# A change to a kernel

A Trainium2 kernel in Tile for eight cores. Each change is traced through the code before it is run; then its result is given, and at the end why.

## The inputs

From the reference program:

~~~python
D_MODEL = 1024
BATCH = 1
SEQ = 256
DEPTH = 1
HEAD_DIM = 64
RWKV_HEADS = 8
RWKV_WIDTH = RWKV_HEADS * HEAD_DIM
DECAY_LORA = 64
AAA_LORA = 64
GATE_LORA = 128
RWKV_PROJ_WIDTH = 3 * RWKV_WIDTH + DECAY_LORA + AAA_LORA + GATE_LORA
GN_EPS = 64e-5
MOBA_HEADS = 8
MOBA_WIDTH = MOBA_HEADS * HEAD_DIM
MOBA_BLOCK = 256
MOBA_TOP_K = 3
MOBA_Q_CHUNK = 64
IN_WIDTH = RWKV_PROJ_WIDTH + 3 * MOBA_WIDTH + 2 * D_MODEL
N_EXPERTS = 32
EXPERT_TOP_K = 4
D_FF = D_MODEL
SWIGLU_LIMIT = 7.0
SWIGLU_ALPHA = 1.702
RMS_EPS = 1e-5
GATE_NEG = -1e30
kernel_name = "hybrid_rwkv7_moba_moe_adaln_block"
_drawn_inputs = setup_float32
def setup_float32(seed: int = 0) -> dict:
    key = jax.random.key(0)
    ks = jax.random.split(key, 32)
    D, F, E = D_MODEL, D_FF, N_EXPERTS
    nrm = lambda k, shape, s: jax.random.normal(k, shape, jnp.float32) * s
    return {
        "x": nrm(ks[0], (BATCH, SEQ, D), 1.0),
        "c": nrm(ks[1], (BATCH, D), 1.0),
        "w_ada": nrm(ks[2], (D, 6 * D), D ** -0.5),
        "b_ada": nrm(ks[3], (6 * D,), 0.02),
        "norm1_g": 1.0 + nrm(ks[4], (D,), 0.02),
        "w_in": nrm(ks[5], (D, IN_WIDTH), D ** -0.5),
        "rwkv_mu": jax.random.uniform(ks[6], (RWKV_PROJ_WIDTH,), jnp.float32),
        "rwkv_w0": jax.random.uniform(ks[7], (RWKV_WIDTH,), jnp.float32, -6.0, -1.0),
        "rwkv_w2": nrm(ks[8], (DECAY_LORA, RWKV_WIDTH), 0.1 * DECAY_LORA ** -0.5),
        "rwkv_a0": nrm(ks[9], (RWKV_WIDTH,), 0.5),
        "rwkv_a2": nrm(ks[10], (AAA_LORA, RWKV_WIDTH), 0.1 * AAA_LORA ** -0.5),
        "rwkv_g2": nrm(ks[11], (GATE_LORA, RWKV_WIDTH), GATE_LORA ** -0.5),
        "rwkv_k_k": 0.85 + nrm(ks[12], (RWKV_WIDTH,), 0.02),
        "rwkv_k_a": 1.0 + nrm(ks[13], (RWKV_WIDTH,), 0.02),
        "rwkv_r_k": nrm(ks[14], (RWKV_HEADS, HEAD_DIM), 0.1),
        "rwkv_ln_w": 1.0 + nrm(ks[15], (RWKV_WIDTH,), 0.02),
        "rwkv_ln_b": nrm(ks[16], (RWKV_WIDTH,), 0.02),
        "w_branch_a": nrm(ks[17], (RWKV_WIDTH, D), RWKV_WIDTH ** -0.5),
        "w_branch_b": nrm(ks[18], (MOBA_WIDTH, D), MOBA_WIDTH ** -0.5),
        "w_out": nrm(ks[19], (D, D), D ** -0.5),
        "norm2_g": 1.0 + nrm(ks[20], (D,), 0.02),
        "router_w": nrm(ks[21], (D, E), D ** -0.5),
        "router_b": nrm(ks[22], (E,), 0.01),
        "exp_w_gate": nrm(ks[23], (E, D, F), D ** -0.5),
        "exp_b_gate": nrm(ks[24], (E, F), 0.02),
        "exp_w_up": nrm(ks[25], (E, D, F), D ** -0.5),
        "exp_b_up": nrm(ks[26], (E, F), 0.02),
        "exp_w_down": nrm(ks[27], (E, F, D), F ** -0.5),
        "exp_b_down": nrm(ks[28], (E, D), 0.02),
        "normf_g": 1.0 + nrm(ks[29], (D,), 0.02),
    }
def setup_float32(seed=0):
    import zlib
    import numpy as np
    out = dict(_drawn_inputs(seed))
    spreads = {}
    factors = {'rwkv_w2': 3.357,
     'rwkv_ln_w': 10.514,
     'rwkv_ln_b': 11.446,
     'router_b': 9.14,
     'exp_b_gate': 8.0,
     'exp_b_up': 21.741,
     'exp_b_down': 8.0,
     'normf_g': 26.751,
     'norm2_g': 4.015}
    for name, (base, spread) in spreads.items():
        noise = np.random.default_rng([zlib.crc32(name.encode()), seed]).standard_normal(out[name].shape)
        drawn = base * np.exp(spread * noise) if base else spread * noise
        out[name] = __import__('jax').numpy.asarray(drawn.astype(out[name].dtype))
    for name, factor in factors.items():
        out[name] = (out[name] * factor).astype(out[name].dtype)
    return out
def setup_inputs():
    return {k: jnp.asarray(v).astype(jnp.bfloat16) for k, v in setup_float32(0).items()}
~~~

## The kernel

This version passes the check below. Parts that the changes do not touch are left out, as marked.

~~~python
import math
from concourse import mybir
import concourse.bass as bass
AX = ("core_a", "core_b", "hbm")
BF = mybir.dt.bfloat16
F32 = mybir.dt.float32
OP = mybir.AluOpType
ACTF = mybir.ActivationFunctionType
AXL = mybir.AxisListType
CAP = 96
C2 = 80
RING = 24
WA, WB = 1, 2
EXTRA = 5
DEPTH = 3
GATE1, GATE2, GATE3 = 11, 12, 14
NEG = -1.0e30
RD = mybir.dt.float32r
FH = mybir.dt.float16
def input_shard_spec():
    return {
        "w_ada": (None, AX),
# ... lines 23 to 33 left out
        "w_branch_a": (None, AX),
        "w_branch_b": (None, AX),
        "w_out": (None, AX),
        "exp_w_gate": (AX, None, None),
        "exp_b_gate": (AX, None),
# ... lines 39 to 44 left out
def kernel(tc, ins, outs):
    nc = tc.nc
    out = outs[0]
    ENG = mybir.EngineType
    SYNC = mybir.DependencyInfo(mybir.DependencyClass.Sync, mybir.DependencyReason.DATA)
    V, S, G, T = nc.vector, nc.scalar, nc.gpsimd, nc.tensor
# ... lines 51 to 55 left out
    ):
        cnt = [0]
        cur = [ap_]
        def sb(shape, dt, name=None, pool=None):
            cnt[0] += 1
            return (pool or cur[0]).tile(shape, dt, name=name or f"t{cnt[0]}")
        def ps(shape=(128, 512), dt=F32):
            cnt[0] += 1
            return pp.tile(list(shape), dt, name=f"p{cnt[0]}", tag="bank")
# ... lines 65 to 71 left out
        pb = [sb([128, 8, 128], BF, f"pb{i}") for i in range(2)]
        fin = [sb([128, 8, 128], BF, f"fin{i}") for i in range(2)]
        fst = [sb([128, 8, 2], F32, f"fst{i}") for i in range(2)]
        with tc.collective(
            replica_groups=[list(range(8))],
            shared_outs=[t[:] for t in (mod_all, y_all, *m_all, st_all, xs_all, *pb, *fin, *fst)],
            sems=14,
        ) as cc:
            def gather(i, dst, src):
                inc = cc.remote_dma_broadcast_einops(
                    dst, src, remote_sem=cc.sems[i], repeat="R p f -> S p R f"
                )
                cc.wait_inc(cc.sems[i], inc, acquire=[dst])
# ... lines 85 to 92 left out
            def after(op, prev):
                tc.add_manual_dep(op.ins, prev.ins.name, SYNC, reason="order")
                return op
            def load(dst, src, depth=DEPTH):
                d = nc.sync.dma_start(out=dst, in_=src)
                if len(chain) >= depth:
                    tc.add_manual_dep(d.ins, chain[-depth].ins.name, SYNC, reason="pace")
                chain.append(d)
                return d
            dum = sb([1, 2], F32, "dum", cp)
            V.memset(dum[:], 0.0)
            S.activation(out=dum[:], in_=dum[:], func=ACTF.Tanh)
            w_ada = sb([128, 8, 768], BF, "w_ada")
            wa_src = ins["w_ada"].rearrange("(k p) f -> p k f", p=128)
            wz = sb([128, 512], BF, "wz", cp)
            V.memset(wz[:], 0.0)
            prow = sb([32, 128], BF, "prow")
            V.memset(prow[:], 0.0)
            x_sb = sb([128, 2, 1024], BF, "x_sb", early)
            small = lambda dst, src: nc.sync.dma_start(out=dst, in_=src)
            crow = sb([8, 128], BF, "crow")
            small(crow[:], ins["c"][0].rearrange("(k p) -> k p", p=128))
            load(w_ada[:, 0:2], wa_src[:, 0:2])
            small(prow[8:16], ins["norm1_g"].rearrange("(k p) -> k p", p=128))
            load(w_ada[:, 2:4], wa_src[:, 2:4])
            small(prow[16:22], ins["b_ada"].rearrange("(k p) -> k p", p=128))
            small(prow[22:30], ins["norm2_g"].rearrange("(k p) -> k p", p=128))
            load(w_ada[:, 4:6], wa_src[:, 4:6])
            load(w_ada[:, 6:8], wa_src[:, 6:8])
            for i in range(2):
                load(x_sb[:, i], ins["x"][0, i * 128 : (i + 1) * 128, :])
            w_in = sb([128, 8, 896], BF, "w_in", early)
            wi = ins["w_in"].rearrange("(k p) f -> p k f", p=128)
            def load_w(dcol, scol, n):
                return load(w_in[:, :, dcol : dcol + n], wi[:, :, scol], depth=DEPTH + 2)
            prb = sb([16, 128], BF, "prb", early)
            V.memset(prb[:], 0.0)
            mu3 = ins["rwkv_mu"][0:1536].rearrange("(j h f) -> h j f", j=3, h=8)
            load_w(384, slice(1536, 1792), 256)
            for j in (1, 0, 2):
                w_ld = load_w(j * 128, bass.ds(pid * 64 + j * 512, 64), 64)
                if j == 0:
                    wA_ld = w_ld
                load_w(j * 128 + 64, bass.ds(pid * 64 + (1792 + j * 512), 64), 64)
            rw = sb([128, 8, 32], BF, "rw", ap_)
            load(rw[:], ins["router_w"].rearrange("(k p) e -> p k e", p=128))
            for j in range(2):
                load_w(640 + j * 128, bass.ds(pid * 128 + (3328 + j * 1024), 128), 128)
            wbr = sb([128, 8, 128], BF, "wbr", ap_)
            load(wbr[0:64], ins["w_branch_a"].rearrange("(h c) d -> c h d", c=64))
            load(wbr[64:128], ins["w_branch_b"].rearrange("(h c) d -> c h d", c=64))
            w_out = sb([128, 8, 128], BF, "w_out", ap_)
            load(w_out[:], ins["w_out"].rearrange("(k p) d -> p k d", p=128))
            wq = {}
            wload = []
            order = [(nm, e) for e in range(4) for nm in ("exp_w_gate", "exp_w_up")]
            order += [("exp_w_down", e) for e in range(4)]
            order = [(nm, e, q) for nm, e in order for q in range(4)]
            def load_experts(i0, i1):
                for i in range(i0, i1):
                    nm, e, q = order[i]
                    src = ins[nm][e].rearrange("(k p) f -> p k f", p=128)
                    if RING <= i < RING + EXTRA:
                        t = sb([128, 2, 1024], BF)
                    else:
                        t = rp.tile([128, 2, 1024], BF, name=f"w_{nm[4:]}_{e}_{q}", tag="wr")
                    if i == len(order) - 1:
                        for cs in (slice(0, 512), slice(512, 1024)):
                            wload.append(load(t[:, :, cs], src[:, 2 * q : 2 * q + 2, cs]))
                    elif i in (GATE1, GATE2, GATE3):
                        half[i] = load(t[:, 0], src[:, 2 * q])
                        for g, op in gates:
                            if i > g:
                                after(half[i], op)
                        wload.append(load(t[:, 1], src[:, 2 * q + 1]))
                    else:
                        wload.append(load(t[:], src[:, 2 * q : 2 * q + 2, :], DEPTH + (i < 4)))
                    wq[nm[4:], e, q] = t
                    for g, op in gates:
                        if i >= g:
                            after(wload[i], op)
            gates = []
            half = {}
            load_experts(0, RING)
            ones = sb([128, 128], BF, "ones", cp)
            G.memset(ones[:], 1.0)
            zero = sb([128, 128], BF, "zero", cp)
            G.memset(zero[:], 0.0)
            def tri(dst, src, op, base, cm, pat, fill=0.0):
                G.affine_select(
                    out=dst, in_=src, pattern=pat, compare_op=op, fill=fill, base=base,
                    channel_multiplier=cm,
                )
            ident = sb([128, 128], BF, "ident", cp)
            tri(ident[:], ones[:], OP.is_equal, 0, 1, [[-1, 128]])
            nc.gpsimd.dma_start(out=prb[0:3, 0:64], in_=mu3[bass.ds(gpid, 1)].rearrange("a j f -> (a j) f"))
            nc.gpsimd.dma_start(out=prb[3:5], in_=ins["rwkv_mu"][1536:1792].rearrange("(j f) -> j f", j=2))
            for i, nm in enumerate(("rwkv_w0", "rwkv_a0", "rwkv_k_k", "rwkv_k_a")):
                nc.gpsimd.dma_start(out=prb[5 + i : 6 + i, 0:64], in_=ins[nm][:].unsqueeze(0))
            identh = sb([128, 128], FH, "identh", cp)
            V.tensor_copy(out=identh[:], in_=ident[:])
            identr = sb([128, 128], RD, "identr", cp)
            V.tensor_copy(out=identr[:], in_=ident[:])
            nid = sb([64, 64], BF, "nid", cp)
            V.tensor_scalar(out=nid[:], in0=ident[0:64, 0:64], scalar1=-1.0, scalar2=None, op0=OP.mult)
# ... lines 198 to 205 left out
            tri(sl[:], ones[:], OP.is_gt, 0, 1, [[-1, 128]])
            def blockdiag(dst, src, b):
                nb = 128 // b
                d3 = dst.rearrange("p (n c) -> p n c", n=nb)
                s3 = src.rearrange("p (n c) -> p n c", n=nb)
                tri(d3, s3, OP.is_ge, 0, 1, [[-b, nb], [0, b]])
                tri(d3, d3, OP.is_ge, b - 1, -1, [[b, nb], [0, b]])
# ... lines 213 to 231 left out
            G.memset(onesf[:], 1.0)
            pw_ = ps()
            def warm(n, w=512, prev=None):
                for j in range(n):
                    op = T.matmul(pw_[:, 0:w], ident[:], wz[:, 0:w], start=True, stop=True)
                    if prev is not None:
                        after(op, prev)
            pcr = ps((128, 8), BF)
            T.transpose(pcr[:], crow[:], ident[0:8, 0:8])
            c_sb = pcr[:]
            th0 = sb([128, 8], F32)
            th0_op = S.activation(out=th0[:], in_=c_sb, func=ACTF.Tanh, scale=0.5)
            sc2 = sb([128, 8], F32)
            V.scalar_tensor_tensor(out=sc2[:], in0=th0[:], scalar=1.0, in1=c_sb, op0=OP.add, op1=OP.mult)
# ... lines 246 to 250 left out
            for k in range(8):
# ... lines 252 to 262 left out
                if k in (1, 3, 5, 7):
                    warm(2 if k < 7 else 9)
            mod = sb([128, 6], F32)
            V.tensor_reduce(out=mod[:], in_=pm[:, 0:12].rearrange("p (b h) -> p b h", h=2), axis=AXL.X, op=OP.add)
            mod_op = V.tensor_tensor(out=mod[:], in0=mod[:], in1=b_ada, op=OP.add)
            gather(0, mod_all[:], mod[:])
            after(wA_ld, mod_op)
            ts_ops = []
            def rstd_of(dst, ss, n, eps, eng=None):
                ts_ops.append(V.tensor_scalar(out=dst, in0=ss, scalar1=1.0 / n, scalar2=eps, op0=OP.mult, op1=OP.add))
                return G.tensor_tensor(out=dst, in0=dst, in1=nhalf[:, 0 : dst.shape[1]], op=OP.pow)
            ss1 = sb([128, 2], F32)
# ... lines 275 to 283 left out
            rs1_op = after(rstd_of(rs1[:], ss1[:], 1024.0, 1e-5), mod_op)
            gsmall = lambda dst, src: after(nc.gpsimd.dma_start(out=dst, in_=src), rs1_op)
            lw = sb([128, 64], BF, "lw", early)
            gsmall(lw[0:64], ins["rwkv_w2"][:, :])
# ... lines 288 to 334 left out
            pop = {}
            def proj(j, prev=None):
                p = ps((128, 258))
                for k in range(8):
                    op = T.matmul(p[:], w_in[:, k, j * 128 : (j + 1) * 128], hT[:, k], start=(k == 0), stop=(k == 7))
                    if k == 0 and prev is not None:
                        after(op, prev)
                pop[j] = op
                return p
            def shift(p, j, dt=RD, prev=None):
                q = mid.tile([128, 256], F32, name="q", bufs=2)
                o = sb([128, 256], dt)
                q_op = S.activation(out=q[:], in_=p[:, 2:258], func=ACTF.Identity, scale=omu[:, j : j + 1])
                s_op = V.scalar_tensor_tensor(out=o[:], in0=p[:, 1:257], scalar=prm[:, j : j + 1], in1=q[:], op0=OP.mult,
                                              op1=OP.add)
                if prev is not None:
                    after(q_op, prev[0])
                    after(s_op, prev[1])
                return o
# ... lines 354 to 363 left out
            qA = mid.tile([128, 256], F32, name="q", bufs=2)
# ... lines 365 to 416 left out
            AR = sb([64, 2, 2, 128], RD)
# ... lines 418 to 435 left out
            tb = sb([128, 256], F32, "tb", ap_)
            S.activation(out=tb[:], in_=pG[:, 2:258], func=ACTF.Tanh, scale=0.5)
            pMs, pNs, X0, No, MT = [], [], [], [], []
            for c in range(2):
# ... lines 440 to 443 left out
                T.matmul(pN[:], AR[:, c, 0], bt[:, c], start=True, stop=True)
                pMs.append(pM)
                pNs.append(pN)
            for c in range(2):
                pM_op = T.matmul(pMs[c][:, 1], kt[:, c], AR[:, c].rearrange("p a t -> p (a t)"), start=True, stop=True)
            for c in range(2):
                x0 = mid.tile([128, 3, 128], FH, name="xnl", bufs=4)
                V.tensor_tensor(out=x0[:, 0], in0=pMs[c][:, 0, 0:128], in1=mxn[:, 0], op=OP.mult)
                nx_op = V.tensor_tensor(out=x0[:, 1], in0=pNs[c][:], in1=mxn[:, 1], op=OP.mult)
                after(G.tensor_tensor(out=x0[:, 2], in0=x0[:, 0], in1=ident[:], op=OP.add), ar1_op)
                X0.append(x0)
            for c in range(2):
                nf = sb([128, 128], F32)
                S.activation(out=nf[:], in_=pNs[c][:], func=ACTF.Copy)
                no = sb([128, 128], FH)
                G.tensor_tensor(out=no[:], in0=nf[:], in1=loff[:], op=OP.mult)
                No.append(no)
            def evac(c, dst, src):
                if c == 0:
                    return V.tensor_copy(out=dst, in_=src)
                return S.activation(out=dst, in_=src, func=ACTF.Copy)
            mm = lambda o, l, r_: T.matmul(o, l, r_, start=True, stop=True)
            def mmacc(o, base, l, r_):
                T.matmul(o, ident[:], base, start=True, stop=False)
                return T.matmul(o, l, r_, start=False, stop=True)
            eop = {}
            def rnd(fn, w, name):
                outs_ = []
                for c in range(2):
                    wc = w[c] if isinstance(w, tuple) else w
                    p = ps((128, wc))
                    fn(c, p)
                    o = mid.tile([128, 384], FH, name=name, bufs=4)
                    eop[len(eop)] = evac(c, o[:, 0:wc], p[:])
                    outs_.append(o)
                return outs_
            P0, P1, P2 = slice(0, 128), slice(128, 256), slice(256, 384)
            X0 = [x[:].rearrange("p a t -> p (a t)") for x in X0]
            def sq(A, c, p):
                mm(p[:, P0], A[c][:, P1], A[c][:, P0])
                return mm(p[:, P1], A[c][:, P0], A[c][:, P1])
            pes = []
            A1 = rnd(lambda c, p: pes.append(sq(X0, c, p)), 256, "xnl")
            a1_pe = pes[-1]
            rk = sb([64, 256], RD)
# ... lines 489 to 496 left out
            vt = sb([128, 2, 128], FH, "vt")
            S.activation(out=vt[:], in_=pv[:], func=ACTF.Copy)
            vr = lambda c: vt[:, c, 0:64]
            lng = sb([128, 2, 64], F32)
            c2g = sb([128, 2, 64], F32)
            pbk = ps((128, 2, 64))
            after(mm(pbk[:, 0], bt[:, 0], identr[0:64, 0:64]), a1_pe)
            mm(pbk[:, 1], kt[:, 0], identr[0:64, 0:64])
            bkT = sb([128, 2, 64], BF)
            S.activation(out=bkT[:], in_=pbk[:], func=ACTF.Copy)
            def lev2(c, p):
                mmacc(p[:, P2], X0[c][:, P2], A1[c][:, P1], X0[c][:, P2])
                sq(A1, c, p)
            A2 = rnd(lev2, 384, "xnl")
            def lev3(c, p):
                mmacc(p[:, P0], A2[c][:, P2], A2[c][:, P1], A2[c][:, P2])
                mm(p[:, P1], A2[c][:, P0], A2[c][:, P1])
            A3 = rnd(lev3, 256, "xnl")
            for c in range(2):
# ... lines 516 to 518 left out
                after(mt_op, eop[2 + 2 * c])
                MT.append(mt)
            Dt = rnd(lambda c, p: mmacc(p[:], A3[c][:, P0], A3[c][:, P1], A3[c][:, P0]), 128, "xnl")
            mx = sb([128, 2], F32)
            mx_ops = [V.reduce_max(out=mx[:, 0:1], in_=pS[:, 0:128], axis=AXL.X),
                      V.reduce_max(out=mx[:, 1:2], in_=pS[:, 128:384], axis=AXL.X)]
            nmx = sb([128, 2], F32)
            V.tensor_scalar(out=nmx[:], in0=mx[:], scalar1=-0.125, scalar2=None, op0=OP.mult)
# ... lines 527 to 529 left out
            sm = sb([128, 2], F32)
            S.activation(out=ex[:, 0:128], in_=pS[:, 0:128], func=ACTF.Exp, scale=0.125, bias=nmx[:, 0:1], accum_out=sm[:, 0:1])
            S.activation(out=ex[:, 128:384], in_=pS[:, 128:384], func=ACTF.Exp, scale=0.125, bias=nmx[:, 1:2], accum_out=sm[:, 1:2])
            rsm = sb([128, 2], F32)
            V.reciprocal(out=rsm[:], in_=sm[:])
# ... lines 535 to 537 left out
            Z = []
            for c in range(2):
# ... lines 540 to 543 left out
                z = sb([128, 128], FH)
                z_op = S.activation(out=z[:, 0 : 64 + 64 * c], in_=pz[:, 0 : 64 + 64 * c], func=ACTF.Copy)
                Z.append(z)
            U_op = z_op
            zw = (64, 128)
            ZW = (slice(256, 320), slice(256, 384))
            def lev5(c, p):
                mm(p[:, P0], No[c][:], Dt[c][:, P0])
                mm(p[:, P1], Dt[c][:, P0], No[c][:])
                mm(p[:, ZW[c]], Dt[c][:, P0], Z[c][:, 0 : zw[c]])
            B1 = rnd(lev5, (320, 384), "xnl")
            def lev6(c, p):
                mmacc(p[:, ZW[c]], B1[c][:, ZW[c]], B1[c][:, P0], B1[c][:, ZW[c]])
                sq(B1, c, p)
            B2 = rnd(lev6, (320, 384), "xnl")
            plr = ps((128, 260))
            after(T.matmul(plr[:, 0:256], ones[0:1, :], lnr[:, 0:256], start=True, stop=True), eop[9])
            after(T.matmul(plr[0:64, 256:260], lnr[:, 256:320], ones[0:1, 0:4], start=True, stop=True), eop[9])
            lnn = sb([128, 256], BF, "lnn", ap_)
            after(V.tensor_copy(out=lnn[:], in_=plr[:, 0:256]), eop[10])
            lnw, lnb, nfg = lnn[:, 0:64], lnn[:, 64:128], lnn[:, 128:256]
            rkw = sb([64, 2], RD)
            after(V.tensor_copy(out=rkw[:], in_=plr[0:64, 256:258]), eop[10])
            pP = ps((128, 3, 128), FH)
            for j in range(3):
                T.transpose(pP[:, j], pr[:, j * 128 : (j + 1) * 128], identh[:])
            pT = sb([128, 3, 128], FH)
            S.activation(out=pT[:], in_=pP[:], func=ACTF.Copy)
            VS = (slice(128, 192), slice(128, 256))
            l7_pe = []
            def lev7(c, p):
                mmacc(p[:, VS[c]], B2[c][:, ZW[c]], B2[c][:, P0], B2[c][:, ZW[c]])
                l7_pe.append(mm(p[:, P0], B2[c][:, P1], B2[c][:, P0]))
            B3 = rnd(lev7, (192, 256), "xnl")
            xg = shift(pE, 4, F32, (ex_op, eop[8]))
            sg = sb([128, 256], F32)
            S.activation(out=sg[:], in_=xg[:], func=ACTF.Tanh, scale=0.5)
            sgb = sb([128, 256], FH)
            G.tensor_scalar(out=sgb[:], in0=sg[:], scalar1=0.5, scalar2=0.5, op0=OP.mult, op1=OP.add)
            pgb = ps((128, 2, 66))
            for c in range(2):
                pgb_op = T.matmul(pgb[:, c, 0:64], sgb[:, c * 128 : (c + 1) * 128], g2w[:], start=True, stop=True)
                after(pgb_op, l7_pe[-1])
                T.matmul(pgb[:, c, 64:66], rk[:, c * 128 : (c + 1) * 128], rkw[:], start=True, stop=True)
            gbt = sb([128, 2, 66], F32)
            S.activation(out=gbt[:], in_=pgb[:], func=ACTF.Copy)
            u_pe = []
            U = rnd(lambda c, p: u_pe.append(mmacc(p[:], B3[c][:, VS[c]], B3[c][:, P0], B3[c][:, VS[c]])), zw, "xnl")
            pO = ps((128, 256))
            po_ops = [T.matmul(pO[64:128, 0:128], vt[:, 0, 64:128], pT[:, 0], start=True, stop=True)]
            po_ops.append(T.matmul(pO[64:128, 128:256], vt[:, 0, 64:128], pT[:, 1], start=True, stop=False))
            T.matmul(pO[64:128, 128:256], vt[:, 1, 64:128], pT[:, 2], start=False, stop=True)
            YP = sb([128, 256], FH, "YP")
            for op in po_ops:
                after(op, u_pe[-1])
            S.activation(out=YP[64:128], in_=pO[64:128], func=ACTF.Copy)
            gather(1, yb_all, YP[64:128])
            gb_ = gbt[:, :, 0:64]
            G.tensor_tensor(out=lng[:], in0=gb_, in1=lnw.unsqueeze(1).broadcast_to([128, 2, 64]), op=OP.mult)
            for c in range(2):
                after(V.scalar_tensor_tensor(out=c2g[:, c], in0=vr(c), scalar=gbt[:, c, 64:65], in1=lnb, op0=OP.mult,
                                             op1=OP.add), eop[14])
            G.tensor_tensor(out=c2g[:], in0=c2g[:], in1=gb_, op=OP.mult)
            pst = ps((64, 64))
            T.matmul(pst[:], bkT[:, 1], vr(0), start=True, stop=False)
            T.matmul(pst[:], bkT[:, 0], U[0][:, 0:64], start=False, stop=True)
            st = sb([64, 64], FH)
            V.tensor_scalar(out=st[:], in0=pst[:], scalar1=dsc[:], scalar2=None, op0=OP.mult)
            pq = ps((64, 128))
            mm(pq[:], U[1][:, 64:128], MT[1][:, 0])
            qs = sb([64, 128], FH)
            V.tensor_tensor(out=qs[:], in0=pq[:], in1=ASt[:, 1], op=OP.add)
            pys, yns = [], []
            rv2 = sb([128, 2], F32)
            for c in range(2):
                py = ps((128, 64))
                T.matmul(py[:], MT[c][:, 2], vr(c), start=True, stop=False)
                T.matmul(py[:], MT[c][:, 0], U[c][:, 0:64], start=False, stop=(c == 0))
                if c == 1:
                    py_op = T.matmul(py[:], qs[:], st[:], start=False, stop=True)
                pys.append(py)
            ba = sb([128, 2, 2], F32)
            for c in range(2):
                bs = sb([128, 6], F32)
                V.bn_stats(out=bs[:], in_=pys[c][:])
                V.bn_aggr(out=ba[:, c], in_=bs[:])
            rv_op = V.tensor_scalar(out=rv2[:], in0=ba[:, :, 1], scalar1=64e-5, scalar2=None, op0=OP.add)
            G.tensor_tensor(out=rv2[:], in0=rv2[:], in1=nhalf[:], op=OP.pow)
            for c in range(2):
                yn = sb([128, 64], F32)
                after(V.scalar_tensor_tensor(out=yn[:], in0=pys[c][:], scalar=ba[:, c, 0:1], in1=lng[:, c], op0=OP.subtract,
                                             op1=OP.mult), rv_op)
                yns.append(yn)
            for c in range(2):
                ya = sb([128, 64], FH)
                V.scalar_tensor_tensor(out=ya[:], in0=yns[c][:], scalar=rv2[:, c : c + 1], in1=c2g[:, c], op0=OP.mult, op1=OP.add)
                pyt = ps((64, 128), FH)
                pyt_op = T.transpose(pyt[:], ya[:], identh[:])
                yp_op = V.tensor_copy(out=YP[0:64, c * 128 : (c + 1) * 128], in_=pyt[:])
                gather(11 + c, ya_all[c], YP[0:64, c * 128 : (c + 1) * 128])
            xsl = sb([128, 2, 128], BF, "xsl", ap_)
            after(V.tensor_copy(out=xsl[:], in_=x_sb[:, :, bass.ds(vpid * 128, 128)]), U_op)
# ... lines 646 to 648 left out
            xTs = sb([128, 256], BF, "xTs", ap_)
            S.activation(out=xTs[:], in_=pxt[:].rearrange("p i f -> p (i f)"), func=ACTF.Copy)
            pbt = ps((128, 64), BF)
            after(T.transpose(pbt[:], bgu[:], ident[0:64, 0:64]), pyt_op)
# ... lines 653 to 668 left out
            after(rwo_op, U_op)
            warm(WA, prev=pyt_op)
            after(half[GATE1], yp_op)
            after(half[GATE2], yp_op)
            for d in wload[GATE1:]:
                after(d, yp_op)
            gates.append((GATE1, yp_op))
            mid_g.__exit__(None, None, None)
            early_g.__exit__(None, None, None)
# ... lines 678 to 682 left out
            for h in range(8):
                T.matmul(pbB[:], wbr[64:128, h], yb_all[:, h], start=(h == 0), stop=(h == 7))
            mB = sb([128, 256], FH)
            V.scalar_tensor_tensor(out=mB[:], in0=tb[:], scalar=1.0, in1=pbB[:], op0=OP.add, op1=OP.mult)
            for c in range(2):
                ts_ = slice(c * 128, (c + 1) * 128)
                pbA = ps((128, 128))
                for h in range(8):
                    pbB_op = T.matmul(pbA[:], wbr[0:64, h], ya_all[c][:, h], start=(h == 0), stop=(h == 7))
                mA = sb([128, 128], FH)
                V.scalar_tensor_tensor(out=mA[:], in0=ta[:, ts_], scalar=1.0, in1=pbA[:], op0=OP.add, op1=OP.mult)
# ... lines 694 to 700 left out
            gg = sb([128, 2, 128], F32, "gg", ap_)
            S.activation(out=gg[:], in_=pg1[:], func=ACTF.Copy)
            g1bc, g2c = gg[:, 0], gg[:, 1]
            g2bc = sb([128, 1024], F32, "g2bc", ap_)
            for h in range(2):
                pg2 = ps()
                for k in range(4):
                    pg2_op = T.matmul(pg2[:, k * 128 : (k + 1) * 128],
                             mb[:, 16 + h * 4 + k : 17 + h * 4 + k].broadcast_to([128, 128]), ident[:], start=True, stop=True)
                    after(pg2_op, pbB_op)
                S.activation(out=g2bc[:, h * 512 : (h + 1) * 512], in_=pg2[:], func=ACTF.Copy)
            plb = ps((128, 32))
            for k in range(8):
                plb_op = T.matmul(plb[:], mb[:, k : k + 1].broadcast_to([128, 128]), rw[:, k], start=(k == 0), stop=False)
                after(plb_op, pbB_op)
            T.matmul(plb[:], ones[0:1, :], rb[:], start=False, stop=True)
            lbias = sb([128, 32], F32, "lbias", ap_)
            V.tensor_copy(out=lbias[:], in_=plb[:])
            warm(WB, prev=pg2_op)
            for d in wload[GATE2:]:
                after(d, mT_op)
            after(half[GATE3], mT_op)
            gates.append((GATE2, mT_op))
            x1T = sb([128, 256], RD)
            sqT = sb([128, 256], RD)
            pl = ps((128, 2, 34))
            pX = [ps((128, 128)) for _ in range(2)]
            for i in range(2):
                ts_ = slice(i * 128, (i + 1) * 128)
                pXT = ps((128, 128))
                for k in range(8):
                    pXT_op = T.matmul(pXT[:], w_out[:, k], m_all[i][:, k], start=(k == 0), stop=(k == 7))
                V.scalar_tensor_tensor(out=x1T[:, ts_], in0=pXT[:], scalar=own[:, 0:1], in1=xTs[:, ts_], op0=OP.mult,
                                       op1=OP.add)
                S.activation(out=sqT[:, ts_], in_=x1T[:, ts_].bitcast(F32), func=ACTF.Square)
            def resid(i, k0, k1, prev):
                for k in range(k0, k1):
                    op = T.matmul(pX[i][:], m_all[i][:, k], w_out[:, k], start=(k == 0), stop=(k == 7))
                    after(op, prev)
                return op
            def logits(i, prev):
                ts_ = slice(i * 128, (i + 1) * 128)
                op = T.matmul(pl[:, i, 0:32], x1T[:, ts_], rwo[:], start=True, stop=True)
                after(op, prev)
                op = T.matmul(pl[:, i, 32:34], sqT[:, ts_], onesr[:, 0:2], start=True, stop=True)
                return after(op, prev)
            px_op = logits(0, pXT_op)
            px_op = resid(0, 0, 5, px_op)
# ... lines 749 to 752 left out
            stt_op = V.tensor_copy(out=stt_[:].rearrange("p (i f) -> p i f", i=2), in_=pl[:, :, 0:33])
            warm(11, prev=pX_op)
            gather(3, st_all[:], stt_[:])
            for d in wload[GATE3:]:
                after(d, stt_op)
            x1 = sb([128, 2, 128], RD, "x1")
            xs = sb([128, 256], FH, "xs")
            for i in range(2):
# ... lines 761 to 794 left out
            gs0 = rot.tile([128, 2, CAP], BF, name="gs")
# ... lines 796 to 801 left out
            def dispatch(e):
                gs = gs0 if e == 0 else rot.tile([128, 2, CAP], BF, name="gs")
# ... lines 804 to 806 left out
                hs = rot.tile([128, 8, CAP], BF, name="hs")
# ... lines 808 to 843 left out
            for e in range(4):
# ... lines 845 to 848 left out
                gt = rot.tile([128, 8, CAP], BF, name="gt")
                th = rot.tile([128, 8, CAP], BF, name="th")
                uu = rot.tile([128, 8, CAP], BF, name="uu")
                hd = sb([128, 8, CAP], BF)
                for h in range(2):
# ... lines 854 to 856 left out
                    for nm in ("w_gate", "w_up"):
# ... lines 858 to 863 left out
                        for f in range(4):
# ... lines 865 to 868 left out
                            else:
                                S.activation(out=uu[:, h * 4 + f], in_=pg[:, f], func=ACTF.Identity, bias=bT[:, 32 + j : 33 + j])
                        if nm == "w_gate":
                            S.activation(out=th[:, fl], in_=gt[:, fl], func=ACTF.Tanh, scale=0.851)
                    V.scalar_tensor_tensor(out=th[:, fl], in0=th[:, fl], scalar=1.0, in1=gt[:, fl], op0=OP.add, op1=OP.mult)
                    V.tensor_scalar(out=uu[:, fl], in0=uu[:, fl], scalar1=8.0, scalar2=-6.0, op0=OP.min, op1=OP.max)
                    V.tensor_tensor(out=hd[:, fl], in0=uu[:, fl], in1=th[:, fl], op=OP.mult)
                hid.append(hd)
                g2s = rot.tile([128, 2, CAP + 1], BF, name="g2s")
                G.tensor_copy(out=g2s[:, :, CAP : CAP + 1], in_=co[:, :, e : e + 1])
# ... lines 879 to 884 left out
                ws = sb([CAP + 1, 256], BF)
                S.activation(out=ws[:], in_=pw[:], func=ACTF.Copy)
                wsc.append(ws)
            brow = G.tensor_tensor(out=ysl[96:97], in0=ysl[96:97],
                                   in1=g2bc[96:97].unsqueeze(1).broadcast_to([1, 4, 1024]), op=OP.mult)
            after(brow, rs2_op)
            py4 = [[ps() for _ in range(2)] for _ in range(2)]
            pa = [sb([128, 1024], BF, f"pa{i}") for i in range(2)]
            def down(pd, e, steps, prev=None):
                for k, h in steps:
                    op = T.matmul(pd[h][:], hid[e][:, k], wq["w_down", e, k // 2][:, k % 2, h * 512 : (h + 1) * 512],
                                  start=(k == 0), stop=(k == 7))
                    if prev is not None:
                        after(op, prev)
                return op
            def scale(pd, e, h, n=512):
                for c in range(0, 512, n):
                    cs = slice(h * 512 + c, h * 512 + c + n)
                    op = V.tensor_tensor(out=ysl[0:CAP, e, cs], in0=pd[h][:, c : c + n], in1=g2bc[0:CAP, cs], op=OP.mult)
                return op
            def scatter(e, h, n=512, prev=None):
                for c in range(0, 512, n):
                    for i in range(2):
                        op = T.matmul(py4[i][h][:, c : c + n], wsc[e][:, i * 128 : (i + 1) * 128],
                                      ysl[:, e, h * 512 + c : h * 512 + c + n], start=(e == 0),
                                      stop=True, skip_group_check=True)
                        if prev is not None:
                            after(op, prev)
                return op
            def overflow():
                flat = lambda nm: rot.tile([128, 8, CAP], BF, name=nm)[:].rearrange("p k c -> p (k c)")
                with tc.For_i(0, 4) as e:
# ... lines 917 to 919 left out
                    with tc.For_i(0, npass) as c:
                        wt = {}
                        for nm in ("exp_w_gate", "exp_w_up", "exp_w_down"):
                            for q in range(4):
                                t = rp.tile([128, 2, 1024], BF, name=f"o_{nm[4:]}_{q}", tag="wr")
                                src = ins[nm][ex].rearrange("a (k p) f -> p (a k) f", p=128)
                                nc.sync.dma_start(out=t[:], in_=src[:, 2 * q : 2 * q + 2, :])
                                wt[nm, q] = t
                        br = rp.tile([128, 2, 1024], BF, name="o_br", tag="wr")
# ... lines 929 to 932 left out
                        gs = rot.tile([128, 2, CAP], BF, name="gs")[:, :, 0:C2]
# ... lines 934 to 936 left out
                        hs = rot.tile([128, 8, CAP], BF, name="hs")[:, :, 0:C2]
# ... lines 938 to 946 left out
                        for h in range(2):
                            hc = slice(h * 512, (h + 1) * 512)
                            pg = [ps((C2, 512)) for _ in range(2)]
                            for n_, nm in enumerate(("exp_w_gate", "exp_w_up")):
                                for k in range(8):
                                    T.matmul(pg[n_][:], hs[:, k], wt[nm, k // 2][:, k % 2, hc], start=(k == 0), stop=False)
                                T.matmul(pg[n_][:], ones[0:1, 0:C2], br[0:1, n_, hc], start=False, stop=True)
                            g_, t_, u_ = (flat(nm)[0:C2, 0:512] for nm in ("gt", "th", "uu"))
                            V.tensor_scalar(out=g_, in0=pg[0][:], scalar1=7.0, scalar2=None, op0=OP.min)
                            V.tensor_scalar(out=u_, in0=pg[1][:], scalar1=7.0, scalar2=-7.0, op0=OP.min, op1=OP.max)
                            S.activation(out=t_, in_=g_, func=ACTF.Tanh, scale=0.851)
                            V.scalar_tensor_tensor(out=t_, in0=t_, scalar=1.0, in1=g_, op0=OP.add, op1=OP.mult)
                            V.scalar_tensor_tensor(out=u_, in0=u_, scalar=1.0, in1=t_, op0=OP.add, op1=OP.mult)
# ... lines 960 to 963 left out
                        g2s = rot.tile([128, 2, CAP + 1], BF, name="g2s")[:, :, 0:C2]
# ... lines 965 to 973 left out
                        for h in range(2):
# ... lines 975 to 977 left out
                                T.matmul(pd[:], hd[:, k], wt["exp_w_down", k // 2][:, k % 2, hc], start=(k == 0), stop=(k == 7))
                            V.tensor_tensor(out=yo[:, hc], in0=pd[:], in1=g2bc[0:C2, hc], op=OP.mult)
                            for i in range(2):
                                T.matmul(py4[i][h][:], ws[:, i * 128 : (i + 1) * 128], yo[:, hc], start=False, stop=True,
                                         skip_group_check=True)
                for i in range(2):
                    for h in range(2):
                        dst = pa[i][:, h * 512 : (h + 1) * 512]
                        if i == 0:
                            S.activation(out=dst, in_=py4[i][h][:], func=ACTF.Copy)
                        else:
                            V.tensor_copy(out=dst, in_=py4[i][h][:])
            def scatter1(e, i, h, prev):
                hc = slice(h * 512, (h + 1) * 512)
                op = T.matmul(py4[i][h][:], wsc[e][:, i * 128 : (i + 1) * 128], ysl[:, e, hc], start=(e == 0), stop=True,
                              skip_group_check=True)
                return after(op, prev)
            ih3 = [[(0, 0), (1, 0), (0, 1), (1, 1)], [], [], []]
            ih = [[(0, 0)], [(1, 0), (0, 1)], [(1, 1)], []]
            kh = [(k, h) for k in range(8) for h in range(2)]
            for e in range(4):
                pd = [ps((CAP, 512)) for _ in range(2)]
                op = None
                for q in range(4):
                    steps = kh[4 * q : 4 * q + 4]
                    if e == 3 and q == 3:
                        steps = [(6, 0), (7, 0), (6, 1), (7, 1)]
                    op = down(pd, e, steps, op)
                    for i, h in (ih if e < 3 else ih3)[q] if e else ():
                        op = scatter1(e - 1, i, h, op)
                if e < 3:
                    scale(pd, e, 0)
                    scale(pd, e, 1)
            def evac(h, n):
                for c in range(0, 512, n):
                    S.activation(out=pa[0][:, h * 512 + c : h * 512 + c + n], in_=py4[0][h][:, c : c + n], func=ACTF.Copy)
                after(V.tensor_copy(out=pa[1][:, h * 512 : (h + 1) * 512], in_=py4[1][h][:]), sc_op)
            for h in range(2):
                sc_op = scale(pd, 3, h, 256)
            op = scatter(3, 0, 256, op)
            evac(0, 512)
            scatter(3, 1, 256, op)
            evac(1, 256)
            with tc.If(more > 0):
                overflow()
            warm(8)
            psums = []
            for i in range(2):
                psums.append(ps((128, 128)))
                T.matmul(psums[i][:], identr[:], x1[:, i], start=True, stop=False)
            for i in range(2):
                inc = cc.remote_dma_broadcast_einops(pb[i][:], pa[i][:].rearrange("p (s d) -> p s d", s=8),
                                                     remote_sem=cc.sems[5 + i], rearrange="R P S F -> S P R F")
                cc.wait_inc(cc.sems[5 + i], inc, acquire=[pb[i][:]])
            for i in range(2):
                for r in range(8):
                    T.matmul(psums[i][:], ident[:], pb[i][:, r], start=False, stop=(r == 7))
                pss2 = sb([128, 2], F32)
                G.memset(pss2[:, 1:2], 0.0)
                S.activation(out=junk[:, 0:128], in_=psums[i][:], func=ACTF.Square, accum_out=pss2[:, 0:1])
                gather(9 + i, fst[i][:], pss2[:])
                po = sb([128, 128], BF)
                po_op = V.tensor_tensor(out=po[:], in0=psums[i][:], in1=nfg, op=OP.mult)
                gather(7 + i, fin[i][:], po[:])
            rs3s = []
            for i in range(2):
                fss = sb([128, 1], F32)
                V.tensor_reduce(out=fss[:], in_=fst[i][:, :, 0:1].rearrange("p r f -> p f r"), axis=AXL.X, op=OP.add)
                rs3 = sb([128, 1], F32)
                after(rstd_of(rs3[:], fss[:], 1024.0, 1e-5), po_op)
                rs3s.append(rs3)
            for i in range(2):
                o_sb = sb([128, 8, 128], BF)
                src = fin[i]
                after(V.tensor_scalar(out=o_sb[:, 0:6], in0=src[:, 0:6], scalar1=rs3s[i][:], scalar2=None, op0=OP.mult),
                      ts_ops[-1])
                S.activation(out=o_sb[:, 6:8], in_=src[:, 6:8], func=ACTF.Identity, scale=rs3s[i][:])
                nc.sync.dma_start(out=out[0, i * 128 : (i + 1) * 128, :], in_=o_sb[:].rearrange("p r d -> p (r d)"))
            rot_g.__exit__(None, None, None)
            late.__exit__(None, None, None)
~~~

## The check

Each version is built for the chip and then run in the instruction-level simulator with its race detector on. The run must end, and the outputs must be finite and agree with the reference within bounds. A version can fail by a data race, a semaphore race, a deadlock, NaN or inf, wrong values, a read of memory that it has not written, or a refusal by the build. The simulator fills memory that was never written with NaN and refuses most reads of bytes that still belong to an earlier tile. Tile gives a tile its slot at its first write; tiles of one tag take their slots in the order in which the code first writes them, while other ready work may be reordered; a deadlock over slots is found when the kernel is built.

## Change 1, to the kernel above

~~~diff
--- before.py
+++ after.py
@@ -140,9 +140,9 @@
                 load_w(640 + j * 128, bass.ds(pid * 128 + (3328 + j * 1024), 128), 128)
             wbr = sb([128, 8, 128], BF, "wbr", ap_)
             load(wbr[0:64], ins["w_branch_a"].rearrange("(h c) d -> c h d", c=64))
-            load(wbr[64:128], ins["w_branch_b"].rearrange("(h c) d -> c h d", c=64))
+            load(wbr[64:128], ins["w_branch_b"].rearrange("(h c) d -> c h d", c=64), DEPTH + 2)
             w_out = sb([128, 8, 128], BF, "w_out", ap_)
-            load(w_out[:], ins["w_out"].rearrange("(k p) d -> p k d", p=128))
+            load(w_out[:], ins["w_out"].rearrange("(k p) d -> p k d", p=128), DEPTH + 2)
             wq = {}
             wload = []
             order = [(nm, e) for e in range(4) for nm in ("exp_w_gate", "exp_w_up")]
@@ -596,7 +596,8 @@
             YP = sb([128, 256], FH, "YP")
             for op in po_ops:
                 after(op, u_pe[-1])
-            S.activation(out=YP[64:128], in_=pO[64:128], func=ACTF.Copy)
+            ypa_op = S.activation(out=YP[64:128], in_=pO[64:128], func=ACTF.Copy)
+            after(wload[GATE1 - 1], ypa_op)
             gather(1, yb_all, YP[64:128])
             gb_ = gbt[:, :, 0:64]
             G.tensor_tensor(out=lng[:], in0=gb_, in1=lnw.unsqueeze(1).broadcast_to([128, 2, 64]), op=OP.mult)
@@ -1020,11 +1021,12 @@
             evac(1, 256)
             with tc.If(more > 0):
                 overflow()
-            warm(8)
             psums = []
             for i in range(2):
                 psums.append(ps((128, 128)))
-                T.matmul(psums[i][:], identr[:], x1[:, i], start=True, stop=False)
+                x1_op = T.matmul(psums[i][:], identr[:], x1[:, i], start=True, stop=False)
+            pw_ = ps()
+            warm(4, prev=x1_op)
             for i in range(2):
                 inc = cc.remote_dma_broadcast_einops(pb[i][:], pa[i][:].rearrange("p (s d) -> p s d", s=8),
                                                      remote_sem=cc.sems[5 + i], rearrange="R P S F -> S P R F")
@@ -1039,19 +1041,17 @@
                 po = sb([128, 128], BF)
                 po_op = V.tensor_tensor(out=po[:], in0=psums[i][:], in1=nfg, op=OP.mult)
                 gather(7 + i, fin[i][:], po[:])
-            rs3s = []
             for i in range(2):
                 fss = sb([128, 1], F32)
-                V.tensor_reduce(out=fss[:], in_=fst[i][:, :, 0:1].rearrange("p r f -> p f r"), axis=AXL.X, op=OP.add)
+                op = V.tensor_reduce(out=fss[:], in_=fst[i][:, :, 0:1].rearrange("p r f -> p f r"), axis=AXL.X, op=OP.add)
+                if i:
+                    after(op, o_op)
                 rs3 = sb([128, 1], F32)
                 after(rstd_of(rs3[:], fss[:], 1024.0, 1e-5), po_op)
-                rs3s.append(rs3)
-            for i in range(2):
                 o_sb = sb([128, 8, 128], BF)
-                src = fin[i]
-                after(V.tensor_scalar(out=o_sb[:, 0:6], in0=src[:, 0:6], scalar1=rs3s[i][:], scalar2=None, op0=OP.mult),
-                      ts_ops[-1])
-                S.activation(out=o_sb[:, 6:8], in_=src[:, 6:8], func=ACTF.Identity, scale=rs3s[i][:])
+                n = (4, 6)[i]
+                o_op = V.tensor_scalar(out=o_sb[:, 0:n], in0=fin[i][:, 0:n], scalar1=rs3[:], scalar2=None, op0=OP.mult)
+                S.activation(out=o_sb[:, n:8], in_=fin[i][:, n:8], func=ACTF.Identity, scale=rs3[:])
                 nc.sync.dma_start(out=out[0, i * 128 : (i + 1) * 128, :], in_=o_sb[:].rearrange("p r d -> p (r d)"))
             rot_g.__exit__(None, None, None)
             late.__exit__(None, None, None)
~~~

### Trace

1. The diff, hunk by hunk.
 - Hunk 1: the DMA into `wbr[64:128]` and the DMA into `w_out` get pacing depth `DEPTH + 2` = 5 instead of 3. Buffers, sources and shapes stay.
 - Hunk 2: the ScalarE copy into `YP[64:128]` is named `ypa_op`, and `wload[GATE1 - 1]` = `wload[10]` gets an edge on it.
 - Hunk 3: `warm(8)` after the `If` is removed. `x1_op` names the identity matmuls into `psums`, `pw_` is rebound to a fresh `ps()` of tag "bank", and `warm(4, prev=x1_op)` follows.
 - Hunk 4: two tail loops become one. `rs3s` and the edge on `ts_ops[-1]` go, the second `tensor_reduce` gets an edge on the first `o_op`, and the VectorE/ScalarE split becomes `n` = 4 then 6.

2. Hunk 1, pacing. `def load(dst, src, depth=DEPTH)` takes the depth as its third positional argument, so the call binds properly. Before `wbr`, the chain holds four `w_ada` loads, two `x_sb` loads, seven `load_w` loads of the first group, `rw`, two more `load_w` loads and the first `wbr` half: 17 entries. `chain[-5]` exists. For the second `wbr` half it is the sixth of those seven loads; for `w_out`, with 18 entries, it is the seventh. Both are earlier entries, so the edge points backwards.

3. Could looser pacing let a reader see unlanded bytes? The destinations are partitions 0:64 and 64:128 of `wbr`, and all of `w_out`, which no other load writes. Readers such as `T.matmul(pbB[:], wbr[64:128, h], ...)` get their waits from Tile's tracking of the tile, not from `chain`. The pacing edge supplied no data order; this closes on the tracked tile access.

4. Hunk 2, which load is index 10? `order` has gate and up for e = 0 in indices 0..7, gate of e = 1 in 8..11. Index 10 is `("exp_w_gate", 1, 2)`. Each trip of `load_experts` appends exactly one entry to `wload` for i in 0..23: at 11, 12 and 14 the first half goes to `half[i]` and only the second is appended. So `wload[10]` is load 10, already made by `load_experts(0, RING)`.

5. Does that edge, from an early-traced DMA to a later ScalarE op, make a cycle? `ypa_op` reads `pO`, which comes from `vt` and `pT`, with edges on `u_pe[-1]`. These rest on `w_in`, `hT`, the mask tiles and small parameters; none is a ring tile. The first reader of a ring tile is in the expert phase, after the mixers. So `ypa_op` has no path back from load 10 through data.

6. Could it have one through pacing or the SP queue? Load 11's first half has pace edges on earlier loads and already `after(half[GATE1], yp_op)`. Loads 11 to 23 carry an edge on `yp_op` as well: `for d in wload[GATE1:]`. Everything following load 10 in the chain already waited for a later event. `yp_op` depends on `py` and `U`, not on load 10. The loads feeding the mixer (`w_in`, and through `chain` also `wbr`, `w_out`) precede load 10 in the chain, and the later parameter loads printed as `gsmall` go through `nc.gpsimd`. Sync DMAs in omitted lines cannot be checked individually; a ready one has no edge on load 10 unless it uses `load`.

7. Ring slots: loads 0..23 are first writes of tag "wr" in code order. Load 10 is delayed, and so are 11..23, which were already delayed longer. No tile of index above 10 is written before it, so the first-write order is kept. No cross-core loop arises from this edge.

8. Hunk 3, name binding. `warm` reads `pw_` as a free variable of `kernel`, and `kernel` itself executes `pw_ = ps()`; the nested function sees the new tile at its next call. All earlier calls, the last printed one being `warm(11, prev=pX_op)`, were traced against the old tile. `ident` and `wz` come from `cp` and were already operands of `warm`: `wz` by memset, `ident` by `affine_select`.

9. Bank count in the tail. The old tile lived until `warm(8)`; its last printed write is now in `warm(11)`. At the tail: `py4` 4 banks, `pd` of e = 3 two, `psums` two, new `pw_` one, 9 at most if nothing has been freed. PSUM has 8 banks. Can the ninth be blocked for ever? `pd` is released after its VectorE `scale` reads, which do not depend on `psums` or `pw_`. `py4` is released after `evac` and the conditional reads in `overflow`, also independent of them. The old arrangement also had 4 + 2 + 1 + 2 = 9 at the same point. A waiting matmul finds a freed bank, so there is no slot deadlock. Inside `overflow` the change leaves one bank more available than before, not less.

10. Does a warm matmul damage the open `psums` groups? The trips are `T.matmul(psums[i][:], identr[:], x1[:, i], start=True, stop=False)` for i = 0, 1, then four 512-column writes to `pw_`, then eight `pb` matmuls per `psums[i]`. The Trainium skill's PSUM page says that a `first_mm` clears bits over the 2 KiB bank holding its output. `pw_` at 512 fp32 is exactly one bank, and each `ps()` tile is padded to one, so `psums[0]` and `psums[1]` keep their bits and their identity term is added to.

11. The `prev` edge: after the loop `x1_op` is the i = 1 matmul, same engine as the warm matmuls. The edge goes forward in trace order. The result of `pw_` is never read, so no uninitialised read is involved, and a bank taken over from `py4` or `pd` is taken only after release. `identr` and `x1` are both float32r as before.

12. Hunk 4, first trip, i = 0: reduce `fst[0]` into `fss`, `tensor_scalar` and the GpSimd `pow` into `rs3`, with the `pow` after `po_op` of i = 1. Then `o_op` writes `o_sb[:, 0:4]` from `fin[0][:, 0:4]`, ScalarE writes `4:8`, and the DMA stores all eight. Second trip: the reduce waits for the first `o_op`, and the split is `0:6` and `6:8`. Both trips cover all eight columns without overlap, so the stores read no unwritten bytes.

13. Can the removed `ts_ops[-1]` edge have carried data? It ordered scaling behind the second `tensor_scalar`. The data path `rs3` (VectorE write, GpSimd rewrite, VectorE and ScalarE read) is tracked by Tile; the arrival of `fin[i]` is covered by `acquire=[dst]` in `gather`. Each trip has its own `rs3`, `fss` and `o_sb`. Nothing hung on the edge but timing.

14. Can the new VectorE order block across cores? `o_op` of trip 0 needs `fin[0]`, hence every core's `po` of i = 0, and via the `pow` its own `po_op` of i = 1. The sends of both `po` tiles and both statistics depend only on `psums`, and no reduce or `o_op` feeds them. The reduce of i = 1 held behind `o_op` of 0 therefore blocks no send. Semaphores 7 to 10 keep one gather each; their increments and waits are untouched.

15. Operand legality: `scalar1=rs3[:]` is `[128, 1]` fp32, and ScalarE takes a per-partition `scale`, which the Trainium skill's activation page allows. All operands are in SBUF, starting at partition 0.

16. Weighing. The riskiest new access is the warm write to the freshly bound `pw_` while two accumulation groups are open; its own bank, obtained only after release, closes it. The riskiest edge is `wload[10]` on `ypa_op`, closed because `ypa_op` reads no ring tile and the following loads were already held for `yp_op`. No fault was found; the forecast is that it runs to the end with matching outputs.

Verdict before the run: it passes the check (chance of passing: 90 in 100).

### Result

The version passed the check.

## Why change 1 passed

A near version deadlocked:

~~~text
concourse.bass_interp.DeadlockException: Deadlock detected!
Tile p289_2055 (needed by I-1991, BassTileConditionalBlock from kernel.py::1022) is waiting for a slot of tag 'bank' of pool 'ps' (bufs=8); only 5 of that tag's slots are held (by p275_1878, p276_1879, p277_1880, p278_1881, p42_273), but this control-flow block can't start until as many are free as its body uses.
If the tiles on a line above must be live at the same time, raise bufs= for their tag or give some of them another tag.
Core 0, ins I-2180, InstMatmult from kernel.py::1027 deadlocked waiting for instruction I-2164, InstMatmult from kernel.py::979 to start in instruction I-2180
[cut]
~~~

From that version to this one:

~~~diff
--- before.py
+++ after.py
@@ -1026,4 +1026,5 @@
                 psums.append(ps((128, 128)))
                 x1_op = T.matmul(psums[i][:], identr[:], x1[:, i], start=True, stop=False)
+            pw_ = ps()
             warm(4, prev=x1_op)
             for i in range(2):
~~~

The likeliest place to break is the rewritten tail after `with tc.If(more > 0): overflow()`. Had `warm(4, prev=x1_op)` kept writing the old `pw_`, that tile would have had to live across the conditional block. `pw_ = ps()` prevents this: the old tile ends before the block, its last printed write being `warm(11, prev=pX_op)`, and the new one takes its first slot after both `psums`.

The near version lacks that line. Its message lists five held banks: four that are likely `py4`, which `overflow` accumulates into, and `p42_273`, likely the old `pw_`. That leaves 3 of `bufs=8`, and the block "can't start until as many are free as its body uses". The old tile could not be released first. The warm matmuls waited for `x1_op`, which comes behind the i = 0 matmul into `psums`, likely I-2180, and that `InstMatmult` waited for I-2164, a matmul likely inside `overflow` filling `pd`, because tiles of one tag are first written in code order. So the block waited for the warm matmuls and they waited for the block.

The rule comes from the message and the stated slot order. In the earlier passing kernel, `warm(8)` also used the old tile after the `If`, but had no `prev`; likely it could be scheduled before the block.

On a chip. No chip run of this version is shown, and a pass in the simulator leaves that open.

The trace in hindsight. The forecast was right, and step 8 decided it: the old tile's last printed write is `warm(11, prev=pX_op)`. The block's need for free banks before starting was missed.

Step 2 is false: "the sixth of those seven loads". With 17 entries `chain[-5]` is the thirteenth, the seventh `load_w` of that group; for `w_out` ("it is the seventh") it is `rw`.

Step 9 is false: "The old arrangement also had 4 + 2 + 1 + 2 = 9 at the same point". The `psums` come after the block, when `pd` is already released. "one bank more available than before" is also false: five held banks block the body, so the old kernel must have freed `pw_` too, leaving 4.

Step 14's "depend only on `psums`" leaves out `nfg`, which `po` also reads, and the `memset` of `pss2`; neither waits for a reduce or `o_op`, so its conclusion stands.

Step 6 rested partly on left-out lines. The run settles the doubts about `wload[10]` and the merged tail loop in the simulator.

To carry over. When a dependency edge moves the last use of a pooled tile behind work that follows a Tile conditional block, count the slots that tile and the others hold across the block against what its body needs before it may start. Check also whether the edge's source takes its own first slot after the block's tiles of the same tag.
